# A change to a kernel

A Trainium2 kernel in raw Bass. Each change is traced through the code before it is run; then its result is given, and at the end why.

## The inputs

From the reference program:

~~~python
D_MODEL = 1024
BATCH = 1
SEQ = 256
DEPTH = 2
RET_HEADS = 4
RET_DK = 256
RET_DV = 512
RET_CHUNK = 128
ROPE_BASE = 10000.0
GN_EPS = 1e-5
NSA_HEADS = 16
NSA_KV_GROUPS = 2
NSA_HD = 64
CMP_LEN = 32
CMP_STRIDE = 16
CMP_HIDDEN = 256
SEL_BLOCK = 64
SEL_TOPK = 8
WINDOW = 512
NSA_Q_BLOCK = 64
FORCED_SCORE = 1e4
REL_BUCKETS = 32
REL_MAX_DIST = 128
FFN_HIDDEN = -(-8 * D_MODEL // (3 * 256)) * 256
EPS = 1e-6
NEG_INF = -1e30
SPLIT_SIZES = (RET_HEADS * RET_DK, RET_HEADS * RET_DK, RET_HEADS * RET_DV, RET_HEADS * RET_DV,
               NSA_HEADS * NSA_HD, 6 * NSA_KV_GROUPS * NSA_HD, 3 * NSA_HEADS, D_MODEL, D_MODEL)
C_IN = sum(SPLIT_SIZES)
CHUNK = 64
Q_BLOCK = 128
HEAD_DIM = 64
A_HEADS = 4
B_HEADS = 8
C_HEADS = 8
IDX_HEADS = 4
IDX_DIM = 64
TOPK_MAX = 256
N_BRANCHES = 3
D_FF = 4 * D_MODEL
PLE_DIM = 256
ROPE_THETA = 10000.0
A_QK = A_HEADS * 2 * HEAD_DIM
A_V = A_HEADS * 2 * HEAD_DIM
A_WIDTH = A_V
B_WIDTH = B_HEADS * HEAD_DIM
C_WIDTH = C_HEADS * HEAD_DIM
def setup_inputs(seed=0):
    out = dict(first_inputs(seed))
    for name, value in second_inputs(seed + 1).items():
        if name != "x":
            out[name + "_2"] = value
    return out
def setup_inputs(seed=0):
    import zlib
    import numpy as np
    out = dict(_drawn_inputs(seed))
    spreads = {}
    factors = {'norm_mix_g': 3.096,
     'cmp_pos_k': 8.0,
     'cmp_pos_v': 4.785,
     'norm_ffn_g': 3.227,
     'norm_final_g': 3.292,
     'a_q_norm_2': 2.772,
     'a_k_norm_2': 3.012,
     'a_lambda_2': 2.74,
     'c_q_norm_2': 8.0,
     'c_k_norm_2': 8.0,
     'idx_k_norm_2': 3.05,
     'ple_norm_2': 6.29}
    for name, (base, spread) in spreads.items():
        noise = np.random.default_rng([zlib.crc32(name.encode()), seed]).standard_normal(out[name].shape)
        drawn = base * np.exp(spread * noise) if base else spread * noise
        out[name] = __import__('jax').numpy.asarray(drawn.astype(out[name].dtype))
    for name, factor in factors.items():
        out[name] = (out[name] * factor).astype(out[name].dtype)
    return out
~~~

## The kernel

This version passes the check below. Parts that the changes do not touch are left out, as marked.

~~~python
from contextlib import ExitStack
import math
import numpy as np
import concourse.bass as bass
from concourse import mybir
F32 = mybir.dt.float32
F32R = mybir.dt.float32r
I32 = mybir.dt.int32
ALU = mybir.AluOpType
ACT = mybir.ActivationFunctionType
AX = mybir.AxisListType.X
P = 128
T = 256
D = 1024
KD = D // P
LAYERS = 2
W = 256
TILE = KD * W
RING = 5
SPLIT = 2
NEG = -1e30
RH, RK, RV = 4, 256, 512
NH, NG, HD = 16, 2, 64
NC = (T - 32) // 16 + 1
FF = 2816
KF = FF // P
# ... lines 27 to 29 left out
        self.banks, self.ring, self.names, self.tiles, self.count, self.before = banks, ring, [], {}, 0, {}
    def add(self, name, tiles=0):
        self.before[name] = len(self.names)
        self.names.append(name)
        self.tiles[name] = list(range(self.count, self.count + tiles))
        self.count += tiles
# ... lines 36 to 47 left out
        for n, (first, last) in enumerate(phases):
# ... lines 49 to 55 left out
class Halves:
# ... lines 57 to 70 left out
        k = 6 if self.plan.last_user(t).startswith("fo") and t == self.plan.tiles[self.plan.last_user(t)][-1] else KD
        return ((0, 4), (4, k))
    def make_high(self, act, nc, L, ph, i):
        tiles = next(v[2] for v in self.plan.phase.values() if v[0] == ph)
        if i >= len(tiles):
            return
        t = tiles[i]
        if i >= SPLIT:
            self.left(act, L, tiles[i - SPLIT])
        s = t % RING
        act.wait_ge(self.loaded[s], 16 * (L * self.plan.tiles_of_slot(s) + t // RING + 1))
        for a, b in self.rows(t):
            nc.scalar.activation(self.high[ph][:, i % SPLIT, a:b, :], self.ring[:, s, a:b, :], ACT.Copy) \
                .then_inc(self.high_done, 1)
    def make_low(self, dve, nc, L, ph, i):
        tiles = next(v[2] for v in self.plan.phase.values() if v[0] == ph)
        if i >= len(tiles):
            return
        t = tiles[i]
        for n, (a, b) in enumerate(self.rows(t)):
            dve.wait_ge(self.high_done, 2 * (L * len(self.plan.split) + self.plan.split.index(t)) + n + 1)
            nc.vector.tensor_tensor(self.low[ph][:, i % SPLIT, a:b, :], self.ring[:, t % RING, a:b, :],
                                    self.high[ph][:, i % SPLIT, a:b, :].bitcast(F32), ALU.subtract) \
                .then_inc(self.low_done, 1)
    def wait_low(self, pe, L, t, n):
        pe.wait_ge(self.low_done, 2 * (L * len(self.plan.split) + self.plan.split.index(t)) + n + 1)
    def features(self, pe, nc, L, t, ps, operand, first=0, chunks=KD, ready=None):
        ph, i, _ = self.plan.phase[t]
        high, low = self.high[ph], self.low[ph]
        hi, lo = operand
        many = chunks > KD
        for j in range(2):
# ... lines 103 to 111 stand in the diff
                last = nc.tensor.matmul(ps[:, j, :], wl, hi[:, c, :], start=False,
                                        stop=(c == chunks - 1 and (j == 1 or not many)))
        return last
    def tokens(self, pe, nc, L, t, ps, operand):
        ph, i, _ = self.plan.phase[t]
        wh, wl = (w[:, i % SPLIT] for w in (self.high[ph], self.low[ph]))
        hi, lo = operand
# ... lines 119 to 127 left out
def overlay(nc, *tensors):
# ... lines 129 to 131 left out
        g.__exit__(None, None, None)
# ... lines 133 to 148 stand in the diff
    for u in range(FF // W):
# ... lines 150 to 154 left out
M_GATE, M_W2K, M_W2V, M_POSK, M_POSV, M_G1, M_G2 = 0, 384, 512, 640, 656, 672, 680
M1 = 688
C_ID, C_ONE, C_MEAN, C_VAR, C_COS, C_SIN, C_DT, C_ROW, C_EPS, C_EPS4, C_GF = \
    0, 128, 256, 384, 512, 1024, 1536, 3072, 3073, 3074, 3075
C1 = 3083
def first_block(nc, outer, ring, x, x_in, w1, m1, c1, onehot, onehot_rev, flip_in, rel):
    plan = first_plan()
    UNITS = len(plan.names)
    with ExitStack() as ctx:
        def sb(name, shape):
            return ctx.enter_context(nc.sbuf_tensor(name, shape, F32))
        def sem(name):
            return outer.enter_context(nc.semaphore(name))
        _, high_p, low_p = overlay(nc, ("before_p", [P, (KF + 32) * T], F32), ("high_p", [P, SPLIT, KD, W], F32R),
                                   ("low_p", [P, SPLIT, KD, W], F32R))
        high_f, low_f, ffh, ffl = overlay(
            nc, ("high_f", [P, SPLIT, KD, W], F32R), ("low_f", [P, SPLIT, KD, W], F32R), ("ffh", [P, KF, T], F32R),
            ("ffl", [P, KF, T], F32R))
        qk = sb("qk", [P, KF, T])
# ... lines 174 to 177 left out
        dev = sb("dev", [P, 16, T])
# ... lines 179 to 181 left out
        tha = sb("tha", [P, KD, T])
        thb = sb("thb", [P, KD, T])
        on = sb("on", [P, KD, T])
# ... lines 185 to 187 left out
        mix = qn
        ah, al = (ctx.enter_context(nc.sbuf_tensor(n, [P, KD, T], F32R)) for n in ("ah", "al"))
# ... lines 190 to 195 left out
        cbias = sb("cbias", [P, NH, 2, 16])
        gates = sb("gates", [P, 2, 48])
# ... lines 198 to 203 left out
        part = tf = work_b[:, 0:1024].rearrange("p (b n) -> p b n", b=2)
# ... lines 205 to 210 stand in the diff
        tab = sb("tab", [33, NH])
        setup = dev[:, 8:16, :].rearrange("p a b -> p (a b)")
        oh, ohr, rowb = setup[0:33, 0:511], setup[0:33, 512:896], setup[0:NH, 1024:1408]
        flip = setup[:, 1408:1408 + P]
# ... lines 215 to 217 left out
        lga = ctx.enter_context(nc.psum_tensor("lga", [P, 512], F32))
        lgb = ctx.enter_context(nc.psum_tensor("lgb", [P, 512], F32))
        tra = ctx.enter_context(nc.psum_tensor("tra", [P, 512], F32))
# ... lines 221 to 227 left out
        cosq = con[:, C_COS:C_COS + 512]
# ... lines 229 to 235 stand in the diff
        unit_done = sem("unit_done")
        bank_read = [sem(f"bank_read{b}") for b in range(ACCS)]
        squares, h_ready, x_final = sem("squares"), sem("h_ready"), sem("x_final")
        rstd_ready, final_root = sem("rstd_ready"), sem("final_root")
        rot_added, wins_ready, gates_set = sem("rot_added"), sem("wins_ready"), sem("gates_set")
        lg_done, lg_read, max_ready, exp_done, coef_ready, prob_ready, tr_done, pta, ptb, av_done, on_ready = (
            sem(n) for n in ("logits_done", "logits_read", "max_ready", "exp_done", "coef_ready", "prob_ready",
                             "transposed", "probT_a", "probT_b", "values_done", "on_ready"))
        halves = Halves(plan, ring, loaded, unit_done, sem)
        halves.place([high_p, high_f], [low_p, low_f])
        high_a, low_a, ffh_ready, ffl_ready = (sem(n) for n in (
            "operand_high", "operand_low", "ff_high", "ff_low"))
        tanh_g, dsq_ready, normed, y_ready, mix_ready = (sem(n) for n in (
            "tanh_g", "dsq_ready", "heads_normed", "y_ready", "mix_ready"))
        link = {e: sem(f"{e}_link") for e in ("dve", "act", "pool")}
        def unit(name):
            return acc[plan.bank(name)]
        def done(eng, L, name):
            eng.wait_ge(unit_done, L * UNITS + plan.n(name) + 1)
# ... lines 255 to 259 left out
        def read(name):
            return bank_read[plan.bank(name)]
        def taken(eng, L, name):
            b = plan.bank(name)
            eng.wait_ge(bank_read[b], L * plan.units_of_bank(b) + plan.n(name) // ACCS + 1)
        block = ctx.enter_context(nc.Block())
        @block.sync
# ... lines 267 to 276 stand in the diff
                sp.dma_start(misc[:], m1[L]).then_inc(misc_in, 16)
                for name in plan.names:
                    for j, t in enumerate(plan.tiles[name]):
# ... lines 280 to 282 left out
                        elif L:
                            raw_read(sp, L - 1, max(v for v in range(plan.count) if v % RING == s))
# ... lines 285 to 290 stand in the diff
                            sp.dma_start(biasr.rearrange("p (h n) -> p h n", h=NH),
# ... lines 292 to 294 left out
        def _(pe):
# ... lines 296 to 306 left out
            def features(L, name, src, chunks=KD):
                ps = begin(L, name)
                ws = [tile(L, t) for t in plan.tiles[name]]
                for j in range(2):
                    for k in range(chunks):
                        last = mm(ps[:, j, :], ws[k // KD][:, k % KD, j * P:(j + 1) * P], src[:, k, :],
                                  start=(k == 0), stop=(k == chunks - 1))
                last.then_inc(unit_done, 1)
            def split_features(L, name, operand, chunks=KD, ready=None):
                ps = begin(L, name)
                tiles = plan.tiles[name]
                for i, t in enumerate(tiles):
                    last = halves.features(pe, nc, L, t, ps, operand, i * KD, chunks, ready)
                    last.then_inc(unit_done if t == tiles[-1] else halves.part_done, 1)
            def split_tokens(L, name):
                ps = begin(L, name)
                halves.tokens(pe, nc, L, plan.tiles[name][0], ps, (ah, al)).then_inc(unit_done, 1)
            def narrow_tokens(L, name, w, n):
# ... lines 325 to 334 stand in the diff
                for k in range(KD):
                    if k % 2 == 0:
# ... lines 337 to 354 stand in the diff
                    split_features(L, f"kr{u}", (ah, al))
                if L == 0:
                    pe.wait_ge(bias_in, 16)
                    pe.wait_ge(cb_copied, 2)
                    pe.wait_ge(row_copied, 1)
# ... lines 360 to 438 left out
                mean(3)
# ... lines 440 to 446 stand in the diff
                for n in range(NH + 2):
                    if n < NH:
# ... lines 449 to 457 left out
                        mm(lgb[:, 256:256 + NC], q[:, 0:P], kc[g * 64:(g + 1) * 64, 0:NC], start=True, stop=True)
# ... lines 459 to 464 stand in the diff
                        if L * NH + n - 1:
# ... lines 466 to 476 left out
                    if n >= 2:
# ... lines 478 to 487 left out
                        mm(o[:, P:T], vs[:, 1, P + g * 64:P + (g + 1) * 64], probT[:, b, 640:768],
# ... lines 489 to 508 stand in the diff
                last = mm(acc[0][:, 0, :], m_one, sq[:, k, :], start=(k == 0), stop=(k == KD - 1))
            last.then_inc(unit_done, 1)
        @block.scalar
        def _(act):
            op = nc.scalar.activation
            def squares_of():
                for p in range(4):
# ... lines 516 to 530 stand in the diff
                    for e2 in range(2):
# ... lines 532 to 548 left out
                def high_halves(src, p):
                    op(ah[:, 2 * p:2 * p + 2, :], src[:, 2 * p:2 * p + 2, :], ACT.Copy).then_inc(high_a, 1)
# ... lines 551 to 554 left out
                halves.make_high(act, nc, L, 0, 0)
# ... lines 556 to 563 stand in the diff
                for u in range(8):
                    done(act, L, f"vr{u}")
                    op(vr[:, :, u * W:(u + 1) * W], unit(f"vr{u}")[:], ACT.Copy).then_inc(read(f"vr{u}"), 1)
# ... lines 567 to 591 left out
                take_query(3)
# ... lines 593 to 600 stand in the diff
                        act.wait_ge(max_ready, L * NH + n + 1)
# ... lines 602 to 607 left out
                        if n < 8:
                            if n >= 2:
                                taken(act, L, f"side{n - 2}")
                            op(th[:, b, :], unit(name)[:], ACT.Tanh, scale=0.5).then_inc(tanh_g, 1)
                        else:
                            m = (n - 8) % 4
                            if n == 8:
# ... lines 615 to 621 stand in the diff
                        if L * NH + m >= 2:
                            act.wait_ge(av_done, L * NH + m - 1)
                        op(probT[:, b, 0:512], tra[:, :], ACT.Copy).then_inc(pta, 1)
                    if n >= 2 and n % 2 == 1:
                        act.wait_ge(av_done, L * NH + n - 1)
                        op(on[:, (n - 2) // 2, :], avo[:, 0:T], ACT.Copy).then_inc(on_ready, 1)
# ... lines 628 to 635 stand in the diff
                for p in squares_of():
# ... lines 637 to 639 left out
                for p in range(4):
                    act.wait_ge(h_ready, L * 16 + 8 + 2 * p + 2)
# ... lines 642 to 663 left out
        def _(dve):
            v = nc.vector
            links = [0]
            def linked(ins):
                links[0] += 1
                ins.then_inc(link["dve"], 1)
                dve.wait_ge(link["dve"], links[0])
            def norm(L, name, gain, h):
                taken(dve, L, name)
                linked(v.reciprocal(rstd[:, 0, :], rstd[:, 0, :]))
# ... lines 674 to 680 stand in the diff
                    v.tensor_tensor(dev[:, 4 * u:4 * u + 4, :], dev[:, 4 * u:4 * u + 4, :],
# ... lines 682 to 686 left out
                def low_halves(src, base):
                    for p in range(4):
                        dve.wait_ge(high_a, L * 16 + base + p + 1)
                        c = slice(2 * p, 2 * p + 2)
                        v.tensor_tensor(al[:, c, :], src[:, c, :], ah[:, c, :].bitcast(F32), ALU.subtract) \
                            .then_inc(low_a, 1)
# ... lines 693 to 749 left out
                for n in range(NH + 2):
# ... lines 751 to 778 left out
                    if n >= 2:
# ... lines 780 to 784 left out
                        v.tensor_copy(probT[0:NC, b, 768:1024], trb[0:NC, 256:512]).then_inc(ptb, 1)
                    if n < 8:
                        dve.wait_ge(tanh_g, L * 8 + n + 1)
                        if n >= 2:
                            dve.wait_ge(y_ready, L * 8 + n - 1)
# ... lines 790 to 814 stand in the diff
                    v.scalar_tensor_tensor(out=x[:, 2 * u:2 * u + 2, :], in0=unit(f"wo{u}")[:], scalar=0.5,
# ... lines 816 to 844 left out
        def _(pool):
            g_ = nc.gpsimd
            links = [0]
            def linked(ins):
                links[0] += 1
# ... lines 850 to 855 stand in the diff
                    taken(pool, L, name)
# ... lines 857 to 874 left out
                for n in range(NH):
# ... lines 876 to 883 left out
                    if n < 8:
                        taken(pool, L, f"side{n}")
                        c = slice(2 * n, 2 * n + 2)
# ... lines 887 to 893 stand in the diff
                for u in range(FF // W):
                    pool.wait_ge(ffh_ready, L * (FF // W) + u + 1)
                    c = slice(2 * u, 2 * u + 2)
                    g_.tensor_tensor(ffl[:, c, :], ft[:, u % 2, :].rearrange("p (a t) -> p a t", a=2),
                                     ffh[:, c, :].bitcast(F32), ALU.subtract).then_inc(ffl_ready, 1)
# ... lines 899 to 901 left out
def weight_tiles(w):
    k, n = w.shape
    out = []
    for u in range(n // W):
        for r in range(0, k, D):
            t = np.zeros((P, KD, W), np.float32)
            c = chunked(w[r:r + D, u * W:(u + 1) * W])
            t[:, :c.shape[1]] = c
            out.append(t.reshape(P, TILE))
    return out
def first_weights(i, w_in, w1k, w1v, w_o_ret, w_o_nsa, w_out, w_ffn_in, w_ffn_out):
# ... lines 913 to 915 left out
    order = np.concatenate([np.concatenate([heads[c], heads[8 + c]]) for c in range(8)])
# ... lines 917 to 923 left out
    out += weight_tiles(w[:, np.concatenate([kvc(2), kvc(4)])])
# ... lines 925 to 931 stand in the diff
    out += weight_tiles(w_ffn_out[i])
# ... lines 933 to 938 left out
    for at, pos in ((M_POSK, pos_k), (M_POSV, pos_v)):
# ... lines 940 to 953 left out
    for hd in range(RH):
# ... lines 955 to 970 left out
HID = 4 * D
KH = HID // P
TOP = 64
ACCS2 = 4
GONE = -3e38
QK_ITEMS = ("ik", "iq", "ck0", "ck1", "cq0", "cq1", "ak0", "ak1", "aq0", "aq1")
def second_plan():
    p = Plan(ACCS2, RING)
    def norm_rot(i):
        if QK_ITEMS[i] != "iq":
# ... lines 981 to 989 stand in the diff
# ... lines 990 to 1024 left out
N_IW, N_GAIN, N_SUB, N_LAM, N_G1, N_G2, N_G3, N_LINIT, N_LREST = 0, 32, 37, 38, 294, 302, 310, 318, 319
M2 = 320
GAIN_OF = {"ik": 0, "ck": 1, "cq": 2, "ak": 3, "aq": 4}
E_ID, E_ONE, E_G1, E_G64, E_HEAD, E_ROT, E_TRI, E_NEG, E_CH, E_S01, E_SNEG, E_FREQ, E_EPS, E_EPS64 = \
# ... lines 1029 to 1034 left out
def second_block(nc, outer, ring, x, w2, m2, c2, pos, pt, out):
    plan = second_plan()
    UNITS = len(plan.names)
    with ExitStack() as ctx:
        def sb(name, shape, dt=F32):
            return ctx.enter_context(nc.sbuf_tensor("b_" + name, shape, dt))
        def sem(name):
            return outer.enter_context(nc.semaphore("b_" + name))
        def pairs(ap):
            return ap.rearrange("p (a t) -> p a t", a=2)
        _, high_p, low_p = overlay(nc, ("b_before_p", [P, 42 * T], F32), ("b_high_p", [P, SPLIT, KD, W], F32R),
                                   ("b_low_p", [P, SPLIT, KD, W], F32R))
        _, high_g, low_g = overlay(nc, ("b_before_g", [P, 64 * T], F32), ("b_high_g", [P, SPLIT, KD, W], F32R),
                                   ("b_low_g", [P, SPLIT, KD, W], F32R))
        high_f, low_f, hidh, hidl = overlay(
            nc, ("b_high_f", [P, SPLIT, KD, W], F32R), ("b_low_f", [P, SPLIT, KD, W], F32R),
            ("b_hidh", [P, KH, T], F32R), ("b_hidl", [P, KH, T], F32R))
# ... lines 1052 to 1055 left out
        gates = sb("gates", [P, 24, T])
        rel = gates[:, 0:6, :].rearrange("p a b -> p (a b)")
# ... lines 1058 to 1065 left out
        ah, al = (ctx.enter_context(nc.sbuf_tensor("b_" + n, [P, KD, T], F32R)) for n in ("ah", "al"))
# ... lines 1067 to 1076 left out
        iw = sb("iw", [P, 2, 4])
        score = sb("score", [P, 384])
# ... lines 1079 to 1084 stand in the diff
        ang = qkv[:, 0, :]
        turn = qkv[:, 1:3, :]
        angs = qkv[:, 3:5, :]
        misc = sb("misc", [P, M2])
# ... lines 1089 to 1091 left out
        con = sb("con", [P, C2])
# ... lines 1093 to 1101 left out
        misc_in, con_in, p_in, out_stored = sem("misc_loaded"), sem("con_loaded"), sem("p_loaded"), sem("out_stored")
# ... lines 1103 to 1105 left out
        squares, h_ready, x_ple = sem("squares"), sem("h_ready"), sem("x_ple")
        qk_rstd, qk_out = sem("qk_rstd"), sem("qk_out")
        idx_done, rel_ready, chosen_ready, lam_exp = sem("idx_done"), sem("rel_ready"), sem("chosen"), sem("lam_exp")
# ... lines 1109 to 1117 left out
        halves = Halves(plan, ring, loaded, unit_done, sem)
        halves.place([high_p, high_g, high_f], [low_p, low_g, low_f])
        high_a, low_a, hidh_ready, hidl_ready = (sem(n) for n in (
            "operand_high", "operand_low", "hidden_high", "hidden_low"))
        link = {e: sem(f"{e}_link") for e in ("dve", "act", "pool")}
        def unit(name):
            return acc[plan.bank(name)]
        def done(eng, L, name):
            eng.wait_ge(unit_done, L * UNITS + plan.n(name) + 1)
# ... lines 1127 to 1131 left out
        def read(name):
            return bank_read[plan.bank(name)]
        def taken(eng, L, name):
            b = plan.bank(name)
            eng.wait_ge(bank_read[b], L * plan.units_of_bank(b) + plan.n(name) // ACCS2 + 1)
# ... lines 1137 to 1159 left out
        def _(pe):
# ... lines 1161 to 1171 left out
            def features(L, name, src, chunks=KD):
                ps = begin(L, name)
                ws = [tile(L, t) for t in plan.tiles[name]]
                for j in range(2):
                    for k in range(chunks):
                        last = mm(ps[:, j, :], ws[k // KD][:, k % KD, j * P:(j + 1) * P], src[:, k, :],
                                  start=(k == 0), stop=(k == chunks - 1))
                last.then_inc(unit_done, 1)
            def split_features(L, name, operand, chunks=KD, ready=None):
                ps = begin(L, name)
                tiles = plan.tiles[name]
                for i, t in enumerate(tiles):
                    last = halves.features(pe, nc, L, t, ps, operand, i * KD, chunks, ready)
                    last.then_inc(unit_done if t == tiles[-1] else halves.part_done, 1)
# ... lines 1186 to 1193 left out
            def split_tokens(L, name):
                ps = begin(L, name)
                halves.tokens(pe, nc, L, plan.tiles[name][0], ps, (ah, al)).then_inc(unit_done, 1)
            def narrow_tokens(L, name, w, n):
# ... lines 1198 to 1207 stand in the diff
                for k in range(KD):
                    if k % 2 == 0:
                        pe.wait_ge(squares, base + k // 2 + 1)
# ... lines 1211 to 1230 left out
                return t(tr[:, 2 * P:3 * P], prob[:, b, 2 * P:3 * P], cmat(E_ID))
# ... lines 1232 to 1241 stand in the diff
                    norm_rot(L, i - 1)
# ... lines 1243 to 1357 left out
                for u in range(4):
                    split_features(L, f"wo{u}", (ah, al), ready=None if u else (low_a, L * 16 + 4))
# ... lines 1360 to 1368 stand in the diff
                pe.wait_ge(p_in, 16 * (L + 1))
# ... lines 1370 to 1372 left out
        def _(act):
            op = nc.scalar.activation
            links = [0]
            def linked(ins):
                links[0] += 1
                ins.then_inc(link["act"], 1)
                act.wait_ge(link["act"], links[0])
            def squares_of():
                for p in range(4):
# ... lines 1382 to 1387 stand in the diff
                name = QK_ITEMS[i]
# ... lines 1389 to 1411 left out
            for L in range(LAYERS):
# ... lines 1413 to 1419 left out
                for p in range(4):
# ... lines 1421 to 1433 stand in the diff
                    halves.make_high(act, nc, L, 0, i + SPLIT)
# ... lines 1435 to 1567 left out
        def _(dve):
            v = nc.vector
            links = [0]
            def linked(ins):
                links[0] += 1
                ins.then_inc(link["dve"], 1)
                dve.wait_ge(link["dve"], links[0])
# ... lines 1575 to 1580 left out
            def item(L, i):
# ... lines 1582 to 1589 left out
                                ALU.mult).then_inc(read(f"rot_{name}"), 1)
# ... lines 1591 to 1610 stand in the diff
                    linked(v.match_replace(score[:, lo:hi], mx8[:, j, :], score[:, lo:hi], GONE))
            dve.wait_ge(con_in, 32)
# ... lines 1613 to 1628 left out
            for L in range(LAYERS):
                def low_halves(src, base):
                    for p in range(4):
                        dve.wait_ge(high_a, L * 16 + base + p + 1)
                        c = slice(2 * p, 2 * p + 2)
                        v.tensor_tensor(al[:, c, :], src[:, c, :], ah[:, c, :].bitcast(F32), ALU.subtract) \
                            .then_inc(low_a, 1)
# ... lines 1636 to 1646 left out
                halves.make_low(dve, nc, L, 0, 3)
# ... lines 1648 to 1663 stand in the diff
                dve.wait_ge(lam_exp, L + 1)
# ... lines 1665 to 1788 left out
            def linked(ins):
                links[0] += 1
                ins.then_inc(link["pool"], 1)
                pool.wait_ge(link["pool"], links[0])
# ... lines 1793 to 1847 left out
    for at in (3584, 3072, 512, 0, 1536, 2048):
        out += weight_tiles(w[:, at:at + 512])
    for at in (4096, 1024, 2560):
# ... lines 1851 to 1866 left out
    for at, g in ((N_G1, g1), (N_G2, g2), (N_G3, g3)):
# ... lines 1868 to 1876 left out
    same = (i[:, None] // 64 == i[None] // 64)
# ... lines 1878 to 1908 left out
    first = [a[n] for n in ("w_in", "cmp_w1_k", "cmp_w1_v", "w_o_ret", "w_o_nsa", "w_out", "w_ffn_in", "w_ffn_out")]
# ... lines 1910 to 1938 left out
~~~

## The check

Each version is built for the chip and then run in the instruction-level simulator with its race detector on. The run must end, and the outputs must be finite and agree with the reference within bounds. A version can fail by a data race, a semaphore race, a deadlock, NaN or inf, wrong values, a read of memory that it has not written, or a refusal by the build. The simulator fills memory that was never written with NaN and refuses most reads of bytes that still belong to an earlier tile.

## Change 1, to the kernel above

~~~diff
--- before.py
+++ after.py
@@ -103,9 +103,9 @@
             for k in range(min(KD, chunks - first)):
                 if j == 0 and k % 4 == 0:
                     self.wait_low(pe, L, t, k // 4)
+                c = first + k
                 if j == 0 and ready and k % 2 == 0:
-                    pe.wait_ge(ready[0], ready[1] + k // 2 + 1)
-                c = first + k
+                    pe.wait_ge(ready[0], ready[1] + c // 2 + 1)
                 wh, wl = (w[:, i % SPLIT, k, j * P:(j + 1) * P] for w in (high, low))
                 nc.tensor.matmul(ps[:, j, :], wh, hi[:, c, :], start=(c == 0 and (j == 0 or not many)), stop=False)
                 nc.tensor.matmul(ps[:, j, :], wh, lo[:, c, :], start=False, stop=False)
@@ -133,16 +133,14 @@
     return found
 def first_plan():
     p = Plan(ACCS, RING)
-    for name, tiles in [("norm1", 0), ("rawk", 1), ("rawv", 1)] + [(f"{c}r{u}", 1) for c in "qk" for u in range(RH)] + [
+    for name, tiles in [("norm1", 0), ("gate", 0), ("rawk", 1), ("rawv", 1)] + [(f"{c}r{u}", 1) for c in "qk" for u in range(RH)] + [
             ("hidk", 2), ("hidv", 2), ("vr0", 1), ("vr1", 1), ("cmp", 0)] + [(f"vr{u}", 1) for u in range(2, 8)] + [
             ("S0", 0), ("S1", 0), ("S2", 0), ("S3", 0), ("keys", 1), ("O0.0", 0), ("O0.1", 0), ("vals", 1),
             ("O1.0", 0), ("O1.1", 0), ("mean0", 0), ("qn0", 1), ("O2.0", 0), ("O2.1", 0), ("mean1", 0), ("var0", 0),
             ("qn1", 1), ("O3.0", 0), ("O3.1", 0), ("mean2", 0), ("var1", 0), ("qn2", 1), ("mean3", 0), ("var2", 0),
-            ("qn3", 1), ("var3", 0), ("gate", 0)] + [(f"side{u}", 1) for u in range(NH)] + [
+            ("qn3", 1), ("var3", 0)] + [(f"side{u}", 1) for u in range(NH)] + [(f"wr{u}", 2) for u in range(4)] + [
             (f"wn{u}", 1) for u in range(4)]:
         p.add(name, tiles)
-    for u in range(4):
-        p.add(f"wr{u}", 2)
     for u in range(4):
         p.add(f"wo{u}", 1)
     p.add("norm2")
@@ -205,6 +203,7 @@
         th = thb[:, 0:4, :].rearrange("p (b c) t -> p b (c t)", b=2)
         gt = tha[:, 0:4, :].rearrange("p (b c) t -> p b (c t)", b=2)
         rstd = sb("rstd", [P, 2, T])
+        early = sb("early", [P, 1])
         stat = sb("stat", [P, 2, 4, 6])
         misc = sb("misc", [P, M1])
         con = sb("con", [P, C1])
@@ -229,7 +228,7 @@
         sinq = con[:, C_SIN:C_SIN + 512]
         decay = con[:, C_DT:C_DT + RH * 384].rearrange("p (h n) -> p h n", h=RH)
         loaded = [sem(f"tile_loaded{s}") for s in range(RING)]
-        misc_in, con_in, x_in_s = sem("misc_loaded"), sem("con_loaded"), sem("x_loaded")
+        misc_in, con_in, x_in_s, set_up_in = (sem(n) for n in ("misc_loaded", "con_loaded", "x_loaded", "set_up_loaded"))
         row_out, bias_in, flipped, bias_set = sem("row_stored"), sem("bias_loaded"), sem("flipped"), sem("bias_set")
         tab_set, row_made, row_copied, cb_made, cb_copied = (sem(n) for n in (
             "tab_set", "row_made", "row_copied", "cb_made", "cb_copied"))
@@ -267,10 +266,6 @@
         def _(sp):
             sp.dma_start(x[:], x_in).then_inc(x_in_s, 16)
             sp.dma_start(con[:], c1).then_inc(con_in, 16)
-            sp.dma_start(tab[0:32, :], rel).then_inc(con_in, 16)
-            sp.dma_start(oh, onehot).then_inc(con_in, 16)
-            sp.dma_start(ohr, onehot_rev).then_inc(con_in, 16)
-            sp.dma_start(flip, flip_in).then_inc(con_in, 16)
             for L in range(LAYERS):
                 if L:
                     sp.wait_ge(h_ready, L * 16)
@@ -285,6 +280,11 @@
                         k = 6 if name.startswith("fo") and j == 2 else KD
                         sp.dma_start(ring[:, s, 0:k, :].rearrange("p k n -> p (k n)"), w1[L, t, :, 0:k * W]).then_inc(loaded[s], 16)
                         if L == 0 and t == RING - 1:
+                            sp.dma_start(tab[0:32, :], rel).then_inc(set_up_in, 16)
+                            sp.dma_start(oh, onehot).then_inc(set_up_in, 16)
+                            sp.dma_start(ohr, onehot_rev).then_inc(set_up_in, 16)
+                            sp.dma_start(flip, flip_in).then_inc(set_up_in, 16)
+                        if L == 0 and t == RING + 1:
                             sp.wait_ge(row_copied, 1)
                             sp.dma_start(row_dram[:, :], rowb).then_inc(row_out, 16)
                             sp.wait_ge(row_out, 16)
@@ -325,10 +325,8 @@
                 ps = begin(L, name)
                 for j in range(2):
                     for k in range(KD):
-                        for half in (ah, al):
-                            last = mm(ps[:, j, 0:n], half[:, k, j * P:(j + 1) * P].bitcast(F32),
-                                      w[:, n * k:n * (k + 1)], start=(k == 0 and half is ah),
-                                      stop=(k == KD - 1 and half is al))
+                        last = mm(ps[:, j, 0:n], htmp[:, k, j * P:(j + 1) * P], w[:, n * k:n * (k + 1)],
+                                  start=(k == 0), stop=(k == KD - 1))
                 last.then_inc(unit_done, 1)
             def norm(L, name, base):
                 ps = begin(L, name)
@@ -337,18 +335,26 @@
                         pe.wait_ge(squares, base + k // 2 + 1)
                     last = mm(ps[:, 0, :], m_one, sq[:, k, :], start=(k == 0), stop=(k == KD - 1))
                 last.then_inc(unit_done, 1)
-            pe.wait_ge(con_in, 80)
-            pe.wait_ge(tab_set, 1)
-            for qt in range(2):
-                for n in range(NC):
-                    o = 255 + P * qt - 16 * n - 31
-                    last = mm((lga, lgb)[qt][:, n * NH:(n + 1) * NH], oh[:, o:o + P], tab[:, :], start=True, stop=True)
-            last.then_inc(cb_made, 1)
-            mm(tra[0:NH, 0:384], tab[:, :], ohr, start=True, stop=True).then_inc(row_made, 1)
+            def set_up():
+                pe.wait_ge(set_up_in, 64)
+                pe.wait_ge(tab_set, 1)
+                for qt in range(2):
+                    for n in range(NC):
+                        o = 255 + P * qt - 16 * n - 31
+                        last = mm((lga, lgb)[qt][:, n * NH:(n + 1) * NH], oh[:, o:o + P], tab[:, :],
+                                  start=True, stop=True)
+                last.then_inc(cb_made, 1)
+                mm(tra[0:NH, 0:384], tab[:, :], ohr, start=True, stop=True).then_inc(row_made, 1)
+            pe.wait_ge(con_in, 16)
             for L in range(LAYERS):
                 norm(L, "norm1", L * 8)
+                pe.wait_ge(misc_in, 16 * (L + 1))
+                pe.wait_ge(h_ready, L * 16 + KD)
+                narrow_tokens(L, "gate", misc[:, M_GATE:M_GATE + 384], 48)
                 split_features(L, "rawk", (ah, al), ready=(low_a, L * 16))
                 split_features(L, "rawv", (ah, al))
+                if L == 0:
+                    set_up()
                 for u in range(RH):
                     split_features(L, f"qr{u}", (ah, al))
                 for u in range(RH):
@@ -440,7 +446,6 @@
                 var(2)
                 split_features(L, "qn3", (ah, al))
                 var(3)
-                narrow_tokens(L, "gate", misc[:, M_GATE:M_GATE + 384], 48)
                 taken(pe, L, "qn3")
                 if L == 0:
                     pe.wait_ge(bias_set, 8)
@@ -459,6 +464,10 @@
                         mm(lgb[:, 272:272 + NC], q[:, P:T], kc[g * 64:(g + 1) * 64, 0:NC], start=True, stop=True) \
                             .then_inc(lg_done, 1)
                         split_features(L, f"side{n}", (ah, al))
+                    if n == NH:
+                        pe.wait_ge(y_ready, L * 8 + 8)
+                    if n >= NH:
+                        features(L, f"wr{n - NH}", dev, 16)
                     if 1 <= n <= NH:
                         b = (n - 1) % 2
                         pe.wait_ge(prob_ready, L * NH + n)
@@ -489,20 +498,18 @@
                            start=False, stop=False)
                         mm(o, vc[0:NC, g * 64:(g + 1) * 64], probT[0:NC, b, 768:1024], start=False, stop=True) \
                             .then_inc(av_done, 1)
+                features(L, "wr2", dev, 16)
+                features(L, "wr3", dev, 16)
                 for u in range(4):
                     split_features(L, f"wn{u}", (ah, al), ready=None if u else (low_a, L * 16 + 4))
-                pe.wait_ge(y_ready, L * 8 + 8)
-                for u in range(4):
-                    features(L, f"wr{u}", dev, 16)
                 for u in range(4):
                     split_features(L, f"wo{u}", (ah, al), ready=None if u else (low_a, L * 16 + 8))
                 norm(L, "norm2", L * 8 + 4)
                 for u in range(FF // W):
                     split_features(L, f"fa{u}", (ah, al), ready=None if u else (low_a, L * 16 + 12))
                     split_features(L, f"fb{u}", (ah, al))
-                pe.wait_ge(ffl_ready, (L + 1) * (FF // W))
                 for u in range(4):
-                    split_features(L, f"fo{u}", (ffh, ffl), KF)
+                    split_features(L, f"fo{u}", (ffh, ffl), KF, ready=None if u else (ffl_ready, L * (FF // W)))
             pe.wait_ge(bank_read[0], LAYERS * plan.units_of_bank(0))
             for k in range(KD):
                 pe.wait_ge(squares, LAYERS * 8 + k // 2 + 1)
@@ -516,15 +523,17 @@
                     yield p
                     op(sq[:, 2 * p:2 * p + 2, :], x[:, 2 * p:2 * p + 2, :], ACT.Square).then_inc(squares, 1)
             def root(name, L):
+                op(early[:, :], con[:, C_EPS:C_EPS + 1], ACT.Sqrt)
                 done(act, L, name)
                 op(rstd[:, 0, :], unit(name)[:, 0, :], ACT.Sqrt, bias=con[:, C_EPS:C_EPS + 1]).then_inc(read(name), 1)
-            act.wait_ge(con_in, 80)
-            act.wait_ge(cb_made, 1)
-            for qt in range(2):
-                src = (lga, lgb)[qt][:, 0:NC * NH].rearrange("p (n h) -> p h n", n=NC)
-                op(cbias[:, :, qt, 0:NC], src, ACT.Copy).then_inc(cb_copied, 1)
-            act.wait_ge(row_made, 1)
-            op(rowb, tra[0:NH, 0:384], ACT.Copy).then_inc(row_copied, 1)
+            def set_up():
+                act.wait_ge(cb_made, 1)
+                for qt in range(2):
+                    src = (lga, lgb)[qt][:, 0:NC * NH].rearrange("p (n h) -> p h n", n=NC)
+                    op(cbias[:, :, qt, 0:NC], src, ACT.Copy).then_inc(cb_copied, 1)
+                act.wait_ge(row_made, 1)
+                op(rowb, tra[0:NH, 0:384], ACT.Copy).then_inc(row_copied, 1)
+            act.wait_ge(con_in, 16)
             act.wait_ge(x_in_s, 16)
             for L in range(LAYERS):
                 def take_heads(u):
@@ -556,8 +565,13 @@
                 for p in range(4):
                     act.wait_ge(h_ready, L * 16 + 2 * p + 2)
                     high_halves(htmp, p)
-                for i in range(1, 12):
+                halves.make_high(act, nc, L, 0, 1)
+                done(act, L, "gate")
+                op(gates[:], unit("gate")[:, :, 0:48], ACT.Tanh, scale=0.5).then_inc(read("gate"), 1)
+                for i in range(2, 12):
                     halves.make_high(act, nc, L, 0, i)
+                    if L == 0 and i == 3:
+                        set_up()
                 for s, name in enumerate(("hidk", "hidv")):
                     done(act, L, name)
                     op(hid[:, s], unit(name)[:, :, 0:NG * NC], ACT.Gelu_apprx_tanh).then_inc(read(name), 1)
@@ -593,8 +607,6 @@
                 head_root(3)
                 for i in range(SPLIT):
                     halves.make_high(act, nc, L, 1, i)
-                done(act, L, "gate")
-                op(gates[:], unit("gate")[:, :, 0:48], ACT.Tanh, scale=0.5).then_inc(read("gate"), 1)
                 for n in range(NH + 2):
                     if n < NH:
                         b = n % 2
@@ -615,7 +627,8 @@
                                 act.wait_ge(y_ready, L * 8 + 8)
                             op((tha if n < 12 else thb)[:, 2 * m:2 * m + 2, :], unit(name)[:], ACT.Tanh, scale=0.5) \
                                 .then_inc(read(name), 1)
-                        halves.make_high(act, nc, L, 1, n + SPLIT)
+                        if n < NH - SPLIT:
+                            halves.make_high(act, nc, L, 1, n + SPLIT)
                     if 1 <= n <= NH:
                         m, b = n - 1, (n - 1) % 2
                         act.wait_ge(tr_done, L * NH + m + 1)
@@ -628,8 +641,8 @@
                 for p in range(4):
                     act.wait_ge(on_ready, L * 8 + 2 * p + 2)
                     high_halves(on, p)
-                for u in range(4):
-                    halves.make_high(act, nc, L, 1, 16 + u + SPLIT)
+                for u in range(4 + SPLIT):
+                    halves.make_high(act, nc, L, 1, 16 + u)
                 for p in range(4):
                     act.wait_ge(mix_ready, L * 4 + p + 1)
                     high_halves(mix, p)
@@ -674,7 +687,7 @@
                 for k in range(KD):
                     v.scalar_tensor_tensor(out=h[:, k, :], in0=x[:, k, :], scalar=misc[:, gain + k:gain + k + 1],
                                            in1=rstd[:, 0, :], op0=ALU.mult, op1=ALU.mult).then_inc(h_ready, 1)
-            dve.wait_ge(con_in, 80)
+            dve.wait_ge(con_in, 16)
             for L in range(LAYERS):
                 def deviations(u):
                     done(dve, L, f"mean{u}")
@@ -790,25 +803,26 @@
                         v.scalar_tensor_tensor(out=gt[:, n % 2, :].rearrange("p (a t) -> p a t", a=2), in0=th[:, n % 2, :].rearrange("p (a t) -> p a t", a=2), scalar=1.0,
                                                in1=unit(f"side{n}")[:], op0=ALU.add, op1=ALU.mult) \
                             .then_inc(read(f"side{n}"), 1)
-                    if n < NH:
+                    if n < NH - SPLIT:
                         halves.make_low(dve, nc, L, 1, n + SPLIT)
-                low_halves(on, 4)
-                def take_nsa(u):
-                    done(dve, L, f"wn{u}")
-                    v.scalar_tensor_tensor(out=mix[:, 2 * u:2 * u + 2, :], in0=thb[:, 2 * u:2 * u + 2, :], scalar=1.0,
-                                           in1=unit(f"wn{u}")[:], op0=ALU.add, op1=ALU.mult) \
-                        .then_inc(read(f"wn{u}"), 1)
-                for u in range(4):
-                    take_nsa(u)
-                    halves.make_low(dve, nc, L, 1, 16 + u + SPLIT)
                 for u in range(4):
                     done(dve, L, f"wr{u}")
+                    v.scalar_tensor_tensor(out=mix[:, 2 * u:2 * u + 2, :], in0=tha[:, 2 * u:2 * u + 2, :], scalar=1.0,
+                                           in1=unit(f"wr{u}")[:], op0=ALU.add, op1=ALU.mult) \
+                        .then_inc(read(f"wr{u}"), 1)
+                    if u == 1:
+                        low_halves(on, 4)
+                    if u >= 2:
+                        halves.make_low(dve, nc, L, 1, 14 + u)
+                for u in range(4):
+                    done(dve, L, f"wn{u}")
                     if u >= 2:
                         dve.wait_ge(mix_ready, L * 4 + u - 1)
                     v.scalar_tensor_tensor(out=part[:, u % 2, :].rearrange("p (a t) -> p a t", a=2),
-                                           in0=tha[:, 2 * u:2 * u + 2, :], scalar=1.0,
-                                           in1=unit(f"wr{u}")[:], op0=ALU.add, op1=ALU.mult) \
-                        .then_inc(read(f"wr{u}"), 1)
+                                           in0=thb[:, 2 * u:2 * u + 2, :], scalar=1.0,
+                                           in1=unit(f"wn{u}")[:], op0=ALU.add, op1=ALU.mult) \
+                        .then_inc(read(f"wn{u}"), 1)
+                    halves.make_low(dve, nc, L, 1, 16 + u + SPLIT)
                 low_halves(mix, 8)
                 for u in range(4):
                     done(dve, L, f"wo{u}")
@@ -850,6 +864,7 @@
                 ins.then_inc(link["pool"], 1)
                 pool.wait_ge(link["pool"], links[0])
             g_.memset(tab[32:33, :], NEG).then_inc(tab_set, 1)
+            pool.wait_ge(tab_set, 1)
             for L in range(LAYERS):
                 pool.wait_ge(misc_in, 16 * (L + 1))
                 for s, name in enumerate(("rawk", "rawv")):
@@ -887,7 +902,7 @@
                         g_.tensor_tensor(dev[:, c, :], dev[:, c, :], gt[:, b, :].rearrange("p (a t) -> p a t", a=2),
                                          ALU.mult).then_inc(y_ready, 1)
                 for u in range(4):
-                    taken(pool, L, f"wr{u}")
+                    taken(pool, L, f"wn{u}")
                     g_.tensor_tensor(mix[:, 2 * u:2 * u + 2, :], mix[:, 2 * u:2 * u + 2, :],
                                      part[:, u % 2, :].rearrange("p (a t) -> p a t", a=2), ALU.add) \
                         .then_inc(mix_ready, 1)
@@ -925,7 +940,7 @@
     out += weight_tiles(w[:, np.concatenate([kvc(3), kvc(5)])])
     out += weight_tiles(w[:, q_n + order])
     out += weight_tiles(w[:, 4096:6144]) + weight_tiles(w[:, 7984:7984 + 2048])
-    out += weight_tiles(w_o_nsa[i][order]) + weight_tiles(w_o_ret[i]) + weight_tiles(w_out[i])
+    out += weight_tiles(w_o_ret[i]) + weight_tiles(w_o_nsa[i][order]) + weight_tiles(w_out[i])
     a, b = weight_tiles(w_ffn_in[i][:, :FF]), weight_tiles(w_ffn_in[i][:, FF:])
     for u in range(FF // W):
         out += [a[u], b[u]]
@@ -981,9 +996,9 @@
             p.add(f"ms_{QK_ITEMS[i]}")
         p.add(f"rot_{QK_ITEMS[i]}")
     p.add("norm1")
+    p.add("iw")
     p.add("ik", 1)
     p.add("iq", 1)
-    p.add("iw")
     norm_rot(0)
     for i in range(2, len(QK_ITEMS)):
         p.add(QK_ITEMS[i], 1)
@@ -1079,6 +1094,7 @@
         mx8 = sb("mx8", [P, 2, 8])
         chosen = sb("chosen", [P, 384])
         rstd = sb("rstd", [P, T])
+        early = sb("early", [P, 1])
         stat = sb("stat", [P, 2, 3, 4])
         cosb = sb("cosb", [P, T])
         sinb = sb("sinb", [P, T])
@@ -1198,10 +1214,8 @@
                 ps = begin(L, name)
                 for j in range(2):
                     for k in range(KD):
-                        for half in (ah, al):
-                            last = mm(ps[:, j, 0:n], half[:, k, j * P:(j + 1) * P].bitcast(F32),
-                                      w[:, n * k:n * (k + 1)], start=(k == 0 and half is ah),
-                                      stop=(k == KD - 1 and half is al))
+                        last = mm(ps[:, j, 0:n], htmp[:, k, j * P:(j + 1) * P], w[:, n * k:n * (k + 1)],
+                                  start=(k == 0), stop=(k == KD - 1))
                 last.then_inc(unit_done, 1)
             def norm(L, name, base):
                 ps = begin(L, name)
@@ -1232,10 +1246,11 @@
             pe.wait_ge(con_in, 32)
             for L in range(LAYERS):
                 norm(L, "norm1", L * 12)
+                pe.wait_ge(misc_in, 16 * (L + 1))
+                pe.wait_ge(h_ready, L * 24 + KD)
+                narrow_tokens(L, "iw", misc[:, N_IW:N_IW + 32], 4)
                 split_features(L, "ik", (ah, al), ready=(low_a, L * 16))
                 split_features(L, "iq", (ah, al))
-                pe.wait_ge(misc_in, 16 * (L + 1))
-                narrow_tokens(L, "iw", misc[:, N_IW:N_IW + 32], 4)
                 norm_rot(L, 0)
                 for i in range(2, len(QK_ITEMS)):
                     split_features(L, QK_ITEMS[i], (ah, al))
@@ -1360,9 +1375,8 @@
                 norm(L, "norm2", L * 12 + 4)
                 for u in range(HID // W):
                     split_features(L, f"up{u}", (ah, al), ready=None if u else (low_a, L * 16 + 8))
-                pe.wait_ge(hidl_ready, (L + 1) * (HID // W))
                 for u in range(4):
-                    split_features(L, f"dn{u}", (hidh, hidl), KH)
+                    split_features(L, f"dn{u}", (hidh, hidl), KH, ready=None if u else (hidl_ready, L * (HID // W)))
                 norm(L, "norm3", L * 12 + 8)
                 for u in range(4):
                     split_features(L, f"pg{u}", (ah, al), ready=None if u else (low_a, L * 16 + 12))
@@ -1382,6 +1396,7 @@
                     yield p
                     op(sq[:, 2 * p:2 * p + 2, :], x[:, 2 * p:2 * p + 2, :], ACT.Square).then_inc(squares, 1)
             def root(L, name):
+                op(early[:, :], con[:, E_EPS:E_EPS + 1], ACT.Sqrt)
                 done(act, L, name)
                 op(rstd[:, :], unit(name)[:, 0, :], ACT.Sqrt, bias=con[:, E_EPS:E_EPS + 1]).then_inc(read(name), 1)
             def raw_item(L, i):
@@ -1421,13 +1436,13 @@
                     act.wait_ge(h_ready, L * 24 + 2 * p + 2)
                     high_halves(htmp, p)
                 halves.make_high(act, nc, L, 0, 1)
+                done(act, L, "iw")
+                op(iw[:], unit("iw")[:, :, 0:4], ACT.Copy, scale=0.5).then_inc(read("iw"), 1)
                 act.wait_ge(misc_in, 16 * (L + 1))
                 raw_item(L, 0)
                 halves.make_high(act, nc, L, 0, 2)
                 raw_item(L, 1)
                 halves.make_high(act, nc, L, 0, 3)
-                done(act, L, "iw")
-                op(iw[:], unit("iw")[:, :, 0:4], ACT.Copy, scale=0.5).then_inc(read("iw"), 1)
                 root_item(L, 0)
                 for i in range(2, len(QK_ITEMS)):
                     raw_item(L, i)
@@ -1591,20 +1606,18 @@
                 if name != "iq":
                     taken(dve, L, f"ms_{name}")
                     v.reciprocal(qkw[:, 0, i % 2, 0:w], qkw[:, 0, i % 2, 0:w]).then_inc(qk_rstd, 1)
-            def index_score(L):
-                dve.wait_ge(rel_ready, L + 1)
-                taken(dve, L, "iw")
-                for j, (lo, hi, base, w) in enumerate(((0, P, 1024, P), (P, 384, 0, T))):
-                    s = score[:, lo:hi]
-                    for hd in range(4):
-                        at = base + ((hd % 2) * 2 + hd // 2) * w
-                        r = rel[:, at:at + w]
-                        if hd == 0:
-                            linked(v.tensor_scalar(s, r, iw[:, j, 0:1], 0.0, ALU.mult, ALU.add))
-                        else:
-                            linked(v.scalar_tensor_tensor(out=s, in0=r, scalar=iw[:, j, hd:hd + 1], in1=s,
-                                                          op0=ALU.mult, op1=ALU.add))
-                linked(v.tensor_tensor(score[:, :], score[:, :], con[:, E_CH:E_CH + 384], ALU.add))
+            def index_score(L, j):
+                lo, hi, base, w = ((0, P, 1024, P), (P, 384, 0, T))[j]
+                s = score[:, lo:hi]
+                for hd in range(4):
+                    at = base + ((hd % 2) * 2 + hd // 2) * w
+                    r = rel[:, at:at + w]
+                    if hd == 0:
+                        linked(v.tensor_scalar(s, r, iw[:, j, 0:1], 0.0, ALU.mult, ALU.add))
+                    else:
+                        linked(v.scalar_tensor_tensor(out=s, in0=r, scalar=iw[:, j, hd:hd + 1], in1=s,
+                                                      op0=ALU.mult, op1=ALU.add))
+                linked(v.tensor_tensor(s, s, con[:, E_CH + lo:E_CH + hi], ALU.add))
             def top_eight():
                 for j, (lo, hi) in enumerate(((0, P), (P, 384))):
                     linked(v.max(mx8[:, j, :], score[:, lo:hi]))
@@ -1648,16 +1661,18 @@
                 for i in range(4):
                     item(L, i)
                     halves.make_low(dve, nc, L, 0, 4 + i)
-                index_score(L)
+                dve.wait_ge(rel_ready, L + 1)
+                taken(dve, L, "iw")
                 for i in range(4, len(QK_ITEMS)):
-                    top_eight()
+                    if i < 6:
+                        index_score(L, i - 4)
                     item(L, i)
                     halves.make_low(dve, nc, L, 0, 4 + i)
-                for i in range(TOP // 8 - (len(QK_ITEMS) - 4)):
+                for i in range(14, 20):
                     top_eight()
-                    halves.make_low(dve, nc, L, 0, 14 + i)
-                for i in range(16, 20):
                     halves.make_low(dve, nc, L, 0, i)
+                for _ in range(TOP // 8 - 6):
+                    top_eight()
                 v.tensor_scalar(chosen[:, :], score[:, :], GONE / 2, NEG, ALU.is_gt, ALU.mult) \
                     .then_inc(chosen_ready, 1)
                 dve.wait_ge(chosen_ready, L + 1)
~~~

### Trace

1. The hunks, in order.
- `Halves.features`: the `ready` wait counts `c = first + k` instead of `k`.
- `first_plan`: `gate` moves behind `norm1`; `wr*` (2 tiles each) moves in front of `wn*`.
- `early` [P,1] is added in both blocks, with a `Sqrt` into it at the head of `root`.
- `tab`, `oh`, `ohr`, `flip` load under `set_up_in`, after tile 4; the row store waits until after tile 6; `con_in` drops to 16.
- `narrow_tokens` reads `htmp` in F32, not `ah`/`al`.
- PE and ACT set-up work moves behind `rawv` and behind `make_high` 3.
- `wr0`, `wr1` enter the attention loop; `wr` results go straight to `mix`, `wn` results through `part`.
- `fo0` and `dn0` wait chunk by chunk.
- `make_high`/`make_low` of tiles 16 and 17 are re-placed; pool takes `wn`.
- `w_o_ret` tiles come before `w_o_nsa`.
- Block 2: `iw` moves forward; `index_score` is split by `j`; `top_eight` is re-spread.

2. Chunk waits. For `fo0`, KF = 22, the tiles have `first` = 0, 8, 16. The waits are `L*11 + c//2 + 1`: 1 to 4, 5 to 8, 9 to 11. Pool increments `ffl_ready` once per two chunks, after waiting `ffh_ready`, so one wait covers both operands. The last wait, 11, equals FF // W. The j = 1 pass follows in PE order. For `dn0`, 32 chunks give 1 to 16, and the old total was 16 per layer; the `hidl` writer is left out. Old callers have `first` = 0, so nothing changes there.

3. Do weights still match tiles? `weight_tiles(w_o_ret[i])` emits two row tiles for each u, as `("wr{u}", 2)` expects, then four for `wn`. `gate` has no tiles. The split list used index 16 for `wn0` and 20 for `wo0` before, with `wr` between them, so `wr` was already outside it; the builder of that list is left out.

4. Set-up in layer 0. Tiles are rawk 0, rawv 1, qr 2 to 5, kr0 6. SP issues the four loads after tile 4, then loads 5 and 6 (freed by tiles 0 and 1), then waits `row_copied`. PE reaches `set_up()` after rawv with `set_up_in` 64 and `tab_set` 1. ACT runs `make_high` 3 (which needs rawv left), then waits `cb_made`. None of these needs tile 7. PE's `bias_in` wait follows kr3, whose tiles load after SP passes the row. No cycle.

5. Do `oh`/`ohr` in `dev[:, 8:16]` survive until rawv? `flip` in the same half already had to survive past kr, so a full 8-chunk buffer such as `htmp` cannot lie there. `lga`, `lgb`, `tra` are reused only after `cb_copied` 2 and `row_copied` 1. `con_in` now has one DMA, so 16 means landed; `set_up_in` is waited only at its full 64.

6. `gate` early. PE waits `misc_in` and `h_ready` L*16 + 8, which is all eight writes of `htmp`. PE runs gate before rawk, so a later overwrite gated by a projection comes after it. ACT takes gate after `make_high` 1, which needs no `left`. Units are norm1 0, gate 1, rawk 2; ACT reads gate without needing any later unit. `gates` comes after `ah`/`al` in allocation, and those are live under the same halves, so the `high_p` overlay does not reach it. Both matmul operands are F32; j = 1's start clears flags, not the finished j = 0 data, as the Trainium skill's PSUM page states.

7. `wr` inside the loop. At n = 16 PE waits `y_ready` L*8 + 8, so all of `dev` is final. `wr0` needs only side units read, and ACT reads side 8 to 15 in its own earlier iterations. `wr2` and `wr3` come after the loop, where DVE is free to read `wr0`. `mix` is `qn`: does DVE overwrite queries still in use? The last logits are n = 15, before `wr0` on PE; matmuls complete in program order by the Trainium skill's TensorE page, so `done(wr0)` closes it.

8. Split operands for `wn`. DVE after `wr1` runs `low_halves(on, 4)`, fed by ACT's `high_halves(on)`, which needs only ACT's own `on_ready`. `make_low` 16 and 17 follow `wr2`, `wr3`; 18 to 21 follow `wn0` to `wn3`. `wn2` needs low 18 (after `wn0`), `wn3` low 19 (after `wn1`). ACT's high 18 leaves tile 16 first. The wn0 load needs slot tile wr+3, that is `wr1`; wo0 needs wr+7. All are consumed earlier on PE. No cycle.

9. Does `mix_ready` now come too early? Pool adds after `wn u` alone, so `mix_ready` 1 can arrive while `wn1` to `wn3` still read `ah`. ACT would then overwrite `ah` through `high_halves(mix, 0)`. Before that loop, however, ACT runs `make_high(..., 16 + u)` for u to 5: index 21 executes `self.left(act, L, tiles[19])`, and tile 19 is `wn3`. The body of `left` is left out, but it guards reuse of the slot PE reads, so `wn3` is done. `al` is rewritten by DVE only after `done(wn3)`.

10. `part`: u = 2 waits `mix_ready` L*4 + 1, so pool has read half 0; u = 3 waits 2. Pool's `taken(wn u)` follows DVE's earlier write of `mix` for that u. `tha` (side 8 to 11) was complete before `wr0` got its bank if the bank count is small; ACT's ordered reads make side 8 to 11 precede the later sides it needed.

11. The bank count ACCS is left out, so step 10 should rest on more: PE at n = 16 has issued transposes up to n = 15, and each side begins only after its bank's earlier reader. Five or more accumulators do not fit beside `lga`, `lgb`, `tra` and the transposition and value banks in eight banks. With at most four, `wr0` waits side 12 or later. Closed.

12. `early`: [P,1], written only by ACT, never read. In block 1 ACT waits `con_in` 16 first. In block 2 the read of `con` now precedes `done`; ACT's own con wait would lie in left-out lines, so some doubt stays there.

13. Block 2. `iw` waits `h_ready` L*24 + 8 and `misc_in`. ACT reads iw before `raw_item(L, 0)`, so `rot_ik` finds its bank free. `index_score(L, 0)` and `(L, 1)` run at i = 4, 5; their slices of `score` and `E_CH` cover 0:128 and 128:384. `top_eight` runs 6 + 2 = 8 times = TOP // 8. `make_low` still goes 8 to 13, then 14 to 19. `rel` lies in `gates`; tiles from 10 on get their low half only after `index_score(L, 1)`, so units using them are later.

14. No fault was found in the printed lines. The riskiest new access is ACT's rewrite of `ah` for `mix`, closed by `left` of tile 19 inside `make_high` 21. The remaining doubt is the unseen ACT con wait in block 2. The forecast is a pass.

Verdict before the run: it passes the check (chance of passing: 77 in 100).

### Result

The version passed the check.

## Why change 1 passed

A near version failed with a data race:

~~~text
RaceCondition: Serialization hazard (Pool instruction with Q7 core 0 writing SBUF partitions 32-47 then Pool instruction with Q7 core 2 writing SBUF partitions 32-47): the earlier instruction is Pool instruction #5 and engine Pool is only synchronized with Pool instructions through #4 when the current instruction issues; two Q7 cores both reading, or both writing, the same 16 SBUF partitions at the same time can corrupt data and hang the Pool engine (seen on trn2 hardware). Make the Pool engine wait for the earlier instruction's completion before it issues the current one.
Earlier instruction:
[cut]
~~~

From that version to this one:

~~~diff
--- before.py
+++ after.py
@@ -865,4 +865,5 @@
                 pool.wait_ge(link["pool"], links[0])
             g_.memset(tab[32:33, :], NEG).then_inc(tab_set, 1)
+            pool.wait_ge(tab_set, 1)
             for L in range(LAYERS):
                 pool.wait_ge(misc_in, 16 * (L + 1))
~~~

It most easily breaks at the first instruction of the printed Pool code, `g_.memset(tab[32:33, :], NEG)`. Its operand starts at partition 32, so core 0 serves partitions 32-47. An operand starting at 0 gives those partitions to core 2.

In the kernel before the change, PE ran `pe.wait_ge(tab_set, 1)` before the layer loop. Pool's `taken(pool, L, "rawk")` needs the rawk product, so it implied that the memset had finished. The change moves that PE wait into `set_up()`, called after rawv, so `taken` on rawk no longer proves it; `misc_in` counts only a DMA.

The added `pool.wait_ge(tab_set, 1)` restores the order. The near version lacks only this line. Its message names core 0 then core 2, both writing 32-47, with Pool synchronized only through #4 while the earlier instruction is #5. That is likely the memset and an early write in the raw key or value work, whose lines are left out.

The message states the rule: Pool must wait for the earlier completion before issuing the later instruction. The GPSIMD page of the Trainium skill agrees that consecutive Pool instructions are no barrier between cores. The hazard is real on trn2; the near version on a chip: not run.

The trace in hindsight. The forecast was right. No step above is false. But step 1 skips the hunk adding `pool.wait_ge(tab_set, 1)`, and step 4 uses "`tab_set` 1" for PE only, so the lost Pool ordering was never examined. Step 14's "riskiest new access" is therefore not the one the near version exposes.

Recounted and holding: waits 1-4, 5-8, 9-11 for `fo0`; 16 for `dn0`; tiles[19] as `wn3`; eight `top_eight` calls.

Steps resting on left-out lines or a guess include: 2 (the `hidl` writer), 3 (split list), 5 (placement of `htmp`), 9 (`left`), 10 and 11 (`ACCS`), 12 (block 2's con wait). The pass settles these doubts for the simulator only.

To carry over. When a change moves another engine's wait on a Pool instruction's semaphore, check whether Pool's own next instructions relied on that wait through a chain. Do so especially when the Pool operands start at different partitions, since the Q7 cores are counted from the operand's start.
